# A change to a kernel

A Trainium2 kernel in Tile. Each change is traced through the code before it is run; then its result is given, and at the end why.

## The inputs

From the reference program:

~~~python
D_MODEL = 1024
BATCH = 1
SEQ = 1024
DEPTH = 1
CHUNK = 64
EPS = 1e-6
N_MOD = 6
D_HGRN = 512
D_S5 = 256
D_LRU = 256
D_MIX = D_HGRN + D_S5 + D_LRU
HGRN_HEADS = 4
HGRN_DK = D_HGRN // HGRN_HEADS
S5_GROUP = 16
S5_GROUPS = D_S5 // S5_GROUP
S5_STATE = 64
S5_DT_MIN = 0.001
S5_DT_MAX = 0.1
LRU_BLOCKS = 4
LRU_BLOCK = D_LRU // LRU_BLOCKS
CONV_W = 4
LRU_C = 8.0
PEER_HEADS = 8
N_KEYS = 128
N_EXPERTS = N_KEYS * N_KEYS
PEER_DQ = 256
PEER_TOPK = 16
PEER_BLOCK = 128
IN_COLS = 4 * D_HGRN + D_S5 + 2 * D_LRU
IN_SPLITS = (D_HGRN, 2 * D_HGRN, 3 * D_HGRN, 4 * D_HGRN, 4 * D_HGRN + D_S5, 4 * D_HGRN + D_S5 + D_LRU)
kernel_name = 'hybrid_hgrn2_s5_rglru_peer_adaln'
~~~

The reference program's inputs, by name, type and shape:

~~~text
x: float32 [1, 1024, 1024]
c: float32 [1, 1024]
w_mod: float32 [1, 1024, 6144]
b_mod: float32 [1, 6144]
g_mix: float32 [1, 1024]
w_in: float32 [1, 1024, 2816]
hgrn_lb_logits: float32 [1, 512]
s5_a_re: float32 [1, 16, 64]
s5_a_im: float32 [1, 16, 64]
s5_b_re: float32 [1, 16, 64, 16]
s5_b_im: float32 [1, 16, 64, 16]
s5_c_re: float32 [1, 16, 16, 64]
s5_c_im: float32 [1, 16, 16, 64]
s5_log_dt: float32 [1, 16]
s5_d: float32 [1, 256]
s5_w_glu: float32 [1, 256, 256]
s5_b_glu: float32 [1, 256]
lru_conv_w: float32 [1, 4, 256]
lru_conv_b: float32 [1, 256]
lru_w_a: float32 [1, 4, 64, 64]
lru_b_a: float32 [1, 256]
lru_w_x: float32 [1, 4, 64, 64]
lru_b_x: float32 [1, 256]
lru_lambda: float32 [1, 256]
g_branch: float32 [1, 1024]
w_out: float32 [1, 1024, 1024]
g_ffn: float32 [1, 1024]
peer_w_q: float32 [1, 1024, 2048]
peer_sub_keys: float32 [1, 2, 128, 128]
peer_u: float32 [1, 16384, 1024]
peer_v: float32 [1, 16384, 1024]
g_final: float32 [1024]
~~~

## The kernel

This version passes the check below. Parts that the changes do not touch are left out, as marked.

~~~python
from contextlib import ExitStack
from itertools import chain
import math
import concourse.bass as bass
import concourse.tile as tile
from concourse import mybir
from concourse._compat import with_exitstack
from concourse.masks import make_identity
F32 = mybir.dt.float32
I32 = mybir.dt.int32
U32 = mybir.dt.uint32
U8 = mybir.dt.uint8
F32R = mybir.dt.float32r
AF = mybir.ActivationFunctionType
OP = mybir.AluOpType
AX = mybir.AxisListType
SEQ = 1024
DM = 1024
KT = DM // 128
EPS = 1e-6
BLOCKS = [2, 2, 2, 2]
NTILE = SEQ // 128
DSET = [2,3,4,5]
ND = len(DSET) * 128
TBM = 256
GT = 16
GA = 8
AGB = 2
SB = 4
OB = 2
GK = 2
PS = 2
PW = 3
DEFER = ()
LM = 1
T4S = 4
S5G = ()
RTG = ()
RTS = ()
OHB = 1
GPRI = [0, 0, 500, 900]
SCP = 3
RSB = 2
PRI = 3000
UP = {}
SG = 8
SB4 = 4
WB = 8
NQ = 4
UHB = 2
UB = 3
WPB = 3
MV = (2, 0)
GT2 = 1
PORD = 1
PSTEP = 2
RF = 4
RB = 5
XO = [0, 0, 0, 0, 0]
XS = 1
XE = [0, 0, 0, 0]
PAD = 192
HRN = 2
EB = 3
PLAN = [("F", 0), ("P", 0, None), ("F", 1), ("F", 2), ("G", 4), ("P", None, 0), ("P", 1, None), ("F", 3), ("D",), ("R",), ("P", None, 1), ("P", 6, None), ("P", 7, 6), ("P", None, 7), ("E",)]
NH = 4
HP = 8
TOPK = 16
NS = HP * TOPK
NK = 128
CANDS = [(a, TOPK // (a + 1)) for a in range(TOPK)]
NCAND = sum(n for _, n in CANDS)
SEG8 = [((0, 8, 1), 0), ((8, 4, 1), 16), ((12, 2, 1), 24), ((14, 2, 1), 29), ((16, 1, 1), 33), ((17, 3, 2), 36)]
NC8 = 20
NEG = -3.0e38
COL_Q, COL_F, COL_I, COL_G, COL_U, COL_X, COL_Z = 0, 512, 1024, 1536, 2048, 2304, 2560
VECS = [("c", 8), ("b_mod", 48), ("g_mix", 8), ("g_branch", 8), ("g_ffn", 8), ("hgrn_lb_logits", 4),
        ("s5_d", 2), ("s5_b_glu", 2), ("lru_conv_b", 2), ("lru_b_a", 2), ("lru_b_x", 2),
        ("lru_lambda", 2), ("lru_conv_w", 8), ("s5_a_re", 8), ("s5_a_im", 8)]
@with_exitstack
def trunk(ctx, tc, x, c, w_mod, b_mod, g_mix, w_in, hgrn_lb_logits, s5_a_re, s5_a_im, s5_b_re, s5_b_im,
          s5_c_re, s5_c_im, s5_log_dt, s5_d, s5_w_glu, s5_b_glu, lru_conv_w, lru_conv_b,
          lru_w_a, lru_b_a, lru_w_x, lru_b_x, lru_lambda, g_branch, w_out, g_ffn,
          peer_w_q, peer_sub_keys, peer_u, peer_v, g_final, out):
    nc = tc.nc
    V, S, G, P_, D = nc.vector, nc.scalar, nc.gpsimd, nc.tensor, nc.sync
    src = {"c": c, "b_mod": b_mod, "g_mix": g_mix, "g_branch": g_branch, "g_ffn": g_ffn,
           "hgrn_lb_logits": hgrn_lb_logits, "s5_d": s5_d, "s5_b_glu": s5_b_glu, "lru_conv_b": lru_conv_b,
           "lru_b_a": lru_b_a, "lru_b_x": lru_b_x, "lru_lambda": lru_lambda, "lru_conv_w": lru_conv_w,
           "s5_a_re": s5_a_re, "s5_a_im": s5_a_im}
    x, w_mod, w_in, w_out, w_q = x[0], w_mod[0], w_in[0], w_out[0], peer_w_q[0]
    u_tab, v_tab, out = peer_u[0], peer_v[0], out[0]
    keep = ctx.enter_context(tc.tile_pool(name="keep", bufs=1))
    pk_ = ctx.enter_context(tc.tile_pool(name="pk", bufs=2))
    rp = ctx.enter_context(tc.tile_pool(name="rp", bufs=RF))
    rctx, fctx = ExitStack(), ExitStack()
    rows_, more, turn = [rp] * RF, [], [0]
    sm = rctx.enter_context(tc.tile_pool(name="sm", bufs=2))
    wp = rctx.enter_context(tc.tile_pool(name="wp", bufs=WPB))
    hp_ = rctx.enter_context(tc.tile_pool(name="hp", bufs=2))
    ps = fctx.enter_context(tc.tile_pool(name="ps", bufs=PS, space=bass.MemoryType.PSUM))
    pg_ = fctx.enter_context(tc.tile_pool(name="pg", bufs=GK, space=bass.MemoryType.PSUM))
    ph = fctx.enter_context(tc.tile_pool(name="ph", bufs=1, space=bass.MemoryType.PSUM))
    pw = fctx.enter_context(tc.tile_pool(name="pw", bufs=PW, space=bass.MemoryType.PSUM))
    const = fctx.enter_context(tc.tile_pool(name="const", bufs=1))
    pp = fctx.enter_context(tc.tile_pool(name="pp", bufs=1))
    t2 = fctx.enter_context(tc.tile_pool(name="t2", bufs=2))
    gp = fctx.enter_context(tc.tile_pool(name="gp", bufs=1))
    sfp = fctx.enter_context(tc.tile_pool(name="sf", bufs=2))
    def bank():
        return ps.tile([128, 512], F32, name="bank")
    def T4():
        return t2.tile([128, 1024], F32, name="s5", bufs=SB)
    def T2():
        return t2.tile([128, 512], F32, name="t2")
    def TS():
        return T4()[:, 0:512]
    def CS():
        return t2.tile([128, 2, TBM], F32, name="lr", bufs=4).rearrange("p a t -> p (a t)")
    def tile_n(pool, name, shape, n, **kw):
        return pool.tile([128] + shape[:-1] + [TBM], F32, name=name, **kw)[(slice(None),) * len(shape) + (slice(0, n),)]
    def mm(o, l, r, st, sp):
        P_.matmul(o, l, r, start=st, stop=sp)
    ident = keep.tile([128, 128], F32, name="ident")
    make_identity(nc, ident)
    ones = const.tile([128, 128], F32, name="ones")
    V.memset(ones, 1.0)
    epsc = keep.tile([128, 1], F32, name="epsc")
    V.memset(epsc, EPS)
    iof = keep.tile([128, 128], F32, name="iof")
    G.iota(iof, [[1, 128]], base=0, channel_multiplier=0, allow_small_or_imprecise_dtypes=True)
    rows = TS()[:, 0:128]
    V.memset(rows, 0.0)
    col = {}
    r0 = 0
    for nm, n in VECS:
        ap = src[nm]
        if nm == "lru_conv_w":
            ap = ap[0].rearrange("w (k p) -> (w k) p", p=128)
        elif nm in ("s5_a_re", "s5_a_im"):
            ap = ap[0].rearrange("(k two) s -> k (two s)", two=2)
        else:
            ap = ap.rearrange("o (k p) -> (o k) p", p=128)
        S.dma_start(out=rows[r0:r0 + n], in_=ap)
        col[nm] = r0
        r0 += n
    cols = const.tile([128, 128], F32, name="cols")
    b0 = bank()
    P_.transpose(b0[:, 0:128], rows, ident)
    V.tensor_copy(cols, b0[:, 0:128])
    def cv(nm, i=0, n=None):
        a = col[nm] + i
        return cols[:, a:a + (1 if n is None else n)]
    cond = const.tile([128, KT], F32, name="cond")
    S.activation(cond, cv("c", 0, 8), AF.Silu)
    mod = const.tile([128, 48], F32, name="mod")
    def load_w4(w, k0, c0):
        t = wp.tile([128, 4, 256], F32, name="w")
        D.dma_start(out=t, in_=w[k0 * 128:(k0 + 4) * 128, c0:c0 + 256].rearrange("(k p) n -> p k n", p=128))
        return t
    def load_w2(w, k0, c0):
        t = wp.tile([128, 2, 512], F32, name="w")
        D.dma_start(out=t, in_=w[k0 * 128:(k0 + 2) * 128, c0:c0 + 512].rearrange("(k p) n -> p k n", p=128))
        return t
    def mod_rows(a, nv):
        pm = bank()
        sv = None
        for k0 in range(0, KT, 2):
            w = load_w2(w_mod, k0, a * 128)
            for k in range(2):
                ck = cond[:, k0 + k:k0 + k + 1]
                if k0 + k < KT - nv:
                    mm(pm, ck.to_broadcast([128, 128]), w[:, k], k0 + k == 0, k0 + k == KT - 1)
                elif sv is None:
                    sv = T2()
                    V.tensor_scalar(sv, w[:, k], ck, None, op0=OP.mult)
                else:
                    V.scalar_tensor_tensor(sv, w[:, k], ck, sv, op0=OP.mult, op1=OP.add)
        if nv:
            mm(pm, ones, sv, False, True)
        return pm
    def mod_cols(a):
        pm = mod_rows(a, MV[0] if a < 16 else MV[1])
        for i in range(4):
            jk = TS()[:, 0:128]
            V.scalar_tensor_tensor(jk, pm[:, i * 128:i * 128 + 128], 1.0, ident, op0=OP.mult, op1=OP.mult,
                                   accum_out=mod[:, a + i:a + i + 1])
        V.tensor_tensor(mod[:, a:a + 4], mod[:, a:a + 4], cv("b_mod", a, 4), OP.add)
    gmod = const.tile([128, KT], F32, name="gmod")
    def load_x(t, q=D):
        xt = T4()
        q.dma_start(out=xt, in_=x[t * 128:(t + 1) * 128])
        return xt
    def rstd_rows(ss, n, p=""):
        sm_ = pk_ if p else sfp
        r = sm_.tile([128, 1], F32, name=p + "rs")
        S.activation(r, ss, AF.Sqrt, bias=epsc, scale=1.0 / n)
        r2 = sm_.tile([128, 1], F32, name=p + "rs2")
        V.reciprocal(r2, r)
        return r2
    def rstd_newton(ss, n, m=1):
        nw = pk_.tile([128, 3, 4], F32, name="nw")
        a, y, t = [nw[:, i, 0:m] for i in range(3)]
        V.tensor_scalar(a, ss, 1.0 / n, EPS, op0=OP.mult, op1=OP.add)
        V.tensor_single_scalar(t.bitcast(I32), a.bitcast(I32), 1, OP.arith_shift_right)
        V.tensor_scalar(y.bitcast(I32), t.bitcast(I32), -1.0, float(0x5F3759DF), op0=OP.mult, op1=OP.add)
        for _ in range(4):
            V.tensor_tensor(t, y, y, OP.mult)
            V.tensor_tensor(t, t, a, OP.mult)
            V.tensor_scalar(t, t, -0.5, 1.5, op0=OP.mult, op1=OP.add)
            V.tensor_tensor(y, y, t, OP.mult)
        return y
    def sumsq(xt, scr, p=""):
        ss = (pk_ if p else sfp).tile([128, 1], F32, name=p + "ss")
        S.activation(scr, xt, AF.Square, accum_out=ss)
        return ss
    lbt = const.tile([128, 4, 4], F32, name="lbt")
    lg = cv("hgrn_lb_logits", 0, 4)
    V.tensor_tensor(lbt[:, 0], lg, lg, OP.subtract)
    S.activation(lbt[:, 1], lbt[:, 0], AF.Exp)
    V.reciprocal(lbt[:, 2], lbt[:, 1])
    V.tensor_tensor(lbt[:, 3], lbt[:, 1], lbt[:, 2], OP.mult)
    lb = const.tile([128, 4], F32, name="lb")
    V.tensor_tensor(lb, lbt[:, 3], lbt[:, 3], OP.subtract)
    lb1 = const.tile([128, 4], F32, name="lb1")
    V.tensor_scalar(lb1, lb, -1.0, 1.0, op0=OP.mult, op1=OP.add)
    state = const.tile([128, NH, 128], F32, name="state")
    V.memset(state, 0.0)
    s5s = const.tile([128, 2, 8], F32, name="s5s")
    V.memset(s5s, 0.0)
    xc_tail = const.tile([128, 2, 3], F32, name="xc_tail")
    V.memset(xc_tail, 0.0)
    lru_h = const.tile([128, 2], F32, name="lru_h")
    V.memset(lru_h, 0.0)
    bcast = {}
    x1d = tc.dram_tile([SEQ, DM], F32, name="x1d")
    h2r = tc.dram_tile([SEQ, DM], F32, name="h2r")
    h2d = tc.dram_tile([128, KT, ND], F32, name="h2d")
    gd = tc.dram_tile([ND // GT, 128, NK, GT], F32, name="gd")
    gff = const.tile([128, KT], F32, name="gff")
    def bc_row(nm, a):
        t = (keep if nm == "gt2" else const).tile([128, DM], F32, name=nm)
        for half in range(2):
            hs = slice(half * 512, half * 512 + 512)
            c0 = a * 128 + half * 512
            br = T2()
            D.dma_start(out=br, in_=b_mod[:, c0:c0 + 512].to_broadcast([128, 512]))
            V.tensor_tensor(t[:, hs], mod_rows(a + 4 * half, MV[1]), br, OP.add)
            yield
        bcast[nm] = t
    def late_mod():
        yield from bc_row("gt1", 16)
        for a in (24, 28, 32, 36):
            mod_cols(a)
            yield
        V.scalar_tensor_tensor(gff, mod[:, 32:40], 1.0, cv("g_ffn", 0, 8), op0=OP.add, op1=OP.mult)
    def branch_norm(y, ks, n):
        TB = y[0].shape[-1]
        nt = TB // 128
        pb = bank()
        for i, k in enumerate(ks):
            s_ = TS()[:, 0:TB]
            S.activation(s_, y[k], AF.Square)
            for j in range(nt):
                P_.matmul(pb[:, j:j + 1], s_[:, j * 128:j * 128 + 128], ones[:, 0:1], start=i + j == 0,
                          stop=i == len(ks) - 1, skip_group_check=True)
        r = inv_rows(pb[:, 0:nt], n)
        for k in ks:
            V.scalar_tensor_tensor(y[k], y[k], cv("g_branch", k), r, op0=OP.mult, op1=OP.mult)
    def inv_rows(sums, n):
        nt = sums.shape[-1]
        rc_ = sfp.tile([128, 4], F32, name="rc")[:, 0:nt]
        S.activation(rc_, sums, AF.Sqrt, bias=epsc, scale=1.0 / n)
        V.reciprocal(rc_, rc_)
        r = bank()
        for j in range(nt):
            mm(r[:, j * 128:j * 128 + 128], rc_[:, j:j + 1].to_broadcast([128, 128]), ident, True, True)
        return r[:, 0:nt * 128]
    def norm_x(xt):
        xn = T4()
        r = rstd_rows(sumsq(xt, xn), DM)
        S.activation(xn, xt, AF.Copy, scale=r)
        return xn
    def norm_T(xn, hT, j, sc_, sh_):
        for half in range(2):
            bk = bank()
            for k in range(4):
                kk = 4 * half + k
                P_.transpose(bk[:, k * 128:k * 128 + 128], xn[:, kk * 128:kk * 128 + 128], ident)
            for k in range(4):
                kk = 4 * half + k
                S.activation(hT[:, kk, j * 128:j * 128 + 128], bk[:, k * 128:k * 128 + 128], AF.Identity,
                             bias=sh_[:, kk:kk + 1], scale=sc_[:, kk:kk + 1])
    later, side, later_done = [], [], [0]
    def front(t0, NT):
        TB = 128 * NT
# ... lines 297 to 303 left out
        def proj(c0):
            bk = bank()[:, 0:2 * TB].rearrange("p (i t) -> p i t", i=2)
            for k0 in (0, 4):
                w = load_w4(w_in, k0, c0)
                for i in range(2):
                    for k in range(4):
                        P_.matmul(bk[:, i], w[:, k, i * 128:i * 128 + 128], hT[:, k0 + k], start=k0 + i + k == 0,
                                  stop=k0 + k == KT - 1, skip_group_check=True)
            return bk
# ... lines 313 to 315 left out
        v = pp.tile([128, TBM // 128, 512], F32, name="v")
        u = tile_n(pp, "u", [2, TB], TB)
        xc = pp.tile([128, 2, TBM + 3], F32, name="xc")[:, :, 0:TB + 3]
        zg = tile_n(pp, "zg", [2, TB], TB)
        yield
        E_ = G if t0 in S5G else V
        def s5_parts():
# ... lines 323 to 334 left out
            for ri in range(2):
                pb = pw.tile([128, 512], F32, name="wq").rearrange("p (k n) -> p k n", k=8)[:, :, 0:n]
# ... lines 337 to 447 left out
        for cc in range(NT):
            sc_ = t2.tile([128, NH, 128], F32, name="scT", bufs=2)
            G.memset(sc_, 0.0)
            scT.append(sc_)
        def level(m):
# ... lines 453 to 456 left out
            for cc in range(NT):
                pk = pw.tile([128, 512], F32, name="wq")
# ... lines 459 to 466 left out
                def odd(a):
                    return a.rearrange("p (n e b) -> p n e b", e=2, b=b)[:, :, 1]
# ... lines 469 to 476 left out
        for m in range(7):
# ... lines 478 to 484 left out
            prn = sfp.tile([128, NH, TBM // (2 * bs)], F32, name=f"pr{m}", bufs=1)[:, :, 0:n]
# ... lines 486 to 549 left out
        for j in range(NT):
# ... lines 551 to 556 left out
            h2 = T4() if t0 + j + 1 < NTILE else hp_.tile([128, KT, TBM], F32, name="hT").rearrange("p k t -> p (k t)")[:, 0:DM]
# ... lines 558 to 565 left out
    def product_keys(t0, NT, h2T):
        TB = 128 * NT
        vals = [sm.tile([128, 16, TOPK], F32, name="vals", bufs=2) for _ in range(NT)]
        inds = [sm.tile([128, 16, TOPK], U32, name="inds", bufs=2) for _ in range(NT)]
        E_ = G if t0 in RTG else None if t0 in RTS else V
        rs = [(sm.tile([128, HP, TOPK], F32, name="best"), sm.tile([128, HP, TOPK], F32, name="ef")) for _ in range(NT)]
        eids = [None if t0 + j in DSET else pk_.tile([128, HP * TOPK], I32, name="eid", bufs=EB) for j in range(NT)]
        for hpi in range(2 * HP):
            if hpi % 2 == 0:
                bks = [pw.tile([128, 512], F32, name="wq") for _ in range(2)]
# ... lines 576 to 582 left out
            qT = sm.tile([128, TBM], F32, name="qT", bufs=2)[:, 0:TB]
# ... lines 584 to 587 left out
            if SCP:
                sc = sm.tile([128, TBM], F32, name="sc", bufs=SCP)[:, 0:TB]
# ... lines 590 to 608 left out
    def top16(vo, io, s_, n):
        rest = sm.tile([128, n], F32, name=f"rest{n}", bufs=RSB)
        V.max(vo[:, 0:8], s_)
        V.max_index(io[:, 0:8], vo[:, 0:8], s_)
        V.match_replace(rest, vo[:, 0:8], s_, NEG)
        V.max(vo[:, 8:16], rest)
        V.max_index(io[:, 8:16], vo[:, 8:16], rest)
    def route_part(vals, inds, E_, r, h0):
        hs, HH = slice(h0, h0 + 4), 4
        vv = vals[:, 2 * h0:2 * h0 + 8].rearrange("p (h e) k -> p h e k", e=2)
        fi = sm.tile([128, 8, TOPK], F32, name="fi", bufs=1)
# ... lines 620 to 622 left out
        cand = sm.tile([128, HH, NCAND], F32, name="cand", bufs=1)
        cidx = sm.tile([128, HH, NCAND], F32, name="cidx", bufs=2)
# ... lines 625 to 634 left out
        cid8 = sm.tile([128, HH, NC8], F32, name="cid8", bufs=2)
# ... lines 636 to 638 left out
        pos = sm.tile([128, HH, TOPK], U32, name="pos", bufs=1)
        for h in range(HH):
            top16(best[:, h0 + h], pos[:, h], cand[:, h], NCAND)
        pf = sm.tile([128, HH, TOPK], F32, name="pf", bufs=1)
        V.tensor_copy(pf, pos)
        if E_ is None:
            for h in range(HH):
                for k in range(TOPK):
                    io, ci, n = (io8, cid8, NC8) if k < 8 else (io50, cidx, NCAND)
                    jk = sm.tile([128, NCAND], F32, name="jk")
                    V.scalar_tensor_tensor(jk[:, 0:n], io, pf[:, h, k:k + 1], ci[:, h], op0=OP.is_equal, op1=OP.mult,
                                           accum_out=ef[:, h0 + h, k:k + 1])
            return
        for k0, hn, io, ci, n in ((0, 4, io8, cid8, NC8), (8, 2, io50, cidx, NCAND)):
            for h in range(0, HH, hn):
                sh = [128, hn, 8, n]
                oh = sm.tile([128, 2 * 8 * NCAND], F32, name="oh", bufs=OHB)[:, 0:hn * 8 * n]
                oh = oh.rearrange("p (h k c) -> p h k c", h=hn, k=8)
                V.tensor_tensor(oh, io.unsqueeze(1).unsqueeze(1).to_broadcast(sh),
                                pf[:, h:h + hn, k0:k0 + 8].unsqueeze(3).to_broadcast(sh), OP.is_equal)
                E_.tensor_tensor(oh, oh, ci[:, h:h + hn].unsqueeze(2).to_broadcast(sh), OP.mult)
                V.tensor_reduce(ef[:, h0 + h:h0 + h + hn, k0:k0 + 8], oh, AX.X, OP.add)
    def route(r, eid, j):
        dense = j is not None
        best, ef = r
        if dense:
            sc4 = sm.tile([128, 2 * 8 * NCAND], F32, name="oh", bufs=OHB)
            tf = sc4[:, 0:2 * NS].rearrange("p (a s) -> p a s", a=2)
            ti = sc4[:, 2 * NS:4 * NS].bitcast(I32).rearrange("p (a s) -> p a s", a=2)
            eid = sc4[:, 4 * NS:5 * NS].bitcast(I32)
            V.tensor_copy(eid, ef.rearrange("p h k -> p (h k)"))
            gate = sc4[:, 5 * NS:6 * NS].rearrange("p (h k) -> p h k", h=HP)
        else:
            gate = pk_.tile([128, HP, TOPK], F32, name="gate", bufs=EB)
        V.tensor_tensor(gate, best, best[:, :, 0:1].to_broadcast([128, HP, TOPK]), OP.subtract)
        S.activation(gate, gate, AF.Exp)
        gs = sm.tile([128, HP], F32, name="gs")
        V.tensor_reduce(gs, gate, AX.X, OP.add)
        V.reciprocal(gs, gs)
        V.tensor_tensor(gate, gate, gs.unsqueeze(2).to_broadcast([128, HP, TOPK]), OP.mult)
        if not dense:
            return eid, gate
        V.tensor_single_scalar(ti[:, 0], eid, 7, OP.arith_shift_right)
        V.tensor_single_scalar(ti[:, 1], eid, 127, OP.bitwise_and)
        V.tensor_copy(tf, ti)
        bk = ph.tile([128, 512], F32, name="rt").rearrange("p (a s) -> p a s", a=4)
        P_.transpose(bk[:, 0], tf[:, 0], ident)
        P_.transpose(bk[:, 1], tf[:, 1], ident)
        P_.transpose(bk[:, 2], gate.rearrange("p h k -> p (h k)"), ident)
        tT = gp.tile([128, 3, NS], F32, name="tT", bufs=len(DSET))
        S.copy(tT, bk[:, 0:3])
        return tT, None
    class Tok:
        pass
    def u_start(t, h2, eid, gate):
        o = Tok()
        o.t, o.h2, o.eid, o.gate = t, h2, eid, gate
        o.act = pk_.tile([128, NS], F32, name="act", bufs=3)
        if t not in DSET:
            o.h2 = pk_.tile([128, DM], F32, name="h2", bufs=1)
            S.dma_start(out=o.h2, in_=h2r[t * 128:(t + 1) * 128])
        return o
    def gates(j, tT):
        for c in range(128 // GT):
            stg = gp.tile([128, NK, GT], F32, name="stg", bufs=1)
            for q in range(GT // 4):
                pg = pg_.tile([128, 4, 128], F32, name="gk")
                oh = gp.tile([128, 2, 4, 128], F32, name="oh2", bufs=OB)
                t4 = slice(c * GT + q * 4, c * GT + q * 4 + 4)
                V.tensor_tensor(oh, iof.unsqueeze(1).unsqueeze(1).to_broadcast([128, 2, 4, 128]),
                                tT[:, 0:2, t4].unsqueeze(3).to_broadcast([128, 2, 4, 128]), OP.is_equal)
                for i in range(4):
                    t = c * GT + q * 4 + i
                    S.activation(oh[:, 0, i], oh[:, 0, i], AF.Copy, scale=tT[:, 2, t:t + 1])
                for i in range(4):
                    mm(pg[:, i], oh[:, 1, i], oh[:, 0, i], True, True)
                S.copy(stg[:, :, q * 4:q * 4 + 4].rearrange("p a t -> p t a"), pg)
            D.dma_start(out=gd[j * (128 // GT) + c], in_=stg)
    def dense():
        fctx.close()
        rctx.close()
        def pool(name, bufs=1, **kw):
            return ctx.enter_context(tc.tile_pool(name=name, bufs=bufs, **kw))
        nt = len(DSET)
        dgb = pool("dgb")
        if RB > RF:
            more.extend([pool("rq", RB - RF)] * (RB - RF))
        if PAD:
            pool("pad").tile([128, PAD], F32, name="pad")
        dv, dk, dw, dga, dh, dp = pool("dv", 2), pool("dk"), pool("dw"), pool("dga"), pool("dh"), pool("dp", 2)
        dpt, dpa, dpv = [pool(n, b, space=bass.MemoryType.PSUM) for n, b in (("dpt", 1), ("dpa", 2), ("dpv", 2))]
        acc = dk.tile([128, nt, DM], F32, name="acc")
        QW = DM // NQ
        hh = dh.tile([128, KT, ND], F32R, name="hh")
        hl = dh.tile([128, KT, ND], F32R, name="hl")
        hr = acc.rearrange("p j d -> p (j d)").rearrange("p (k t) -> p k t", k=KT)
        for k in range(KT):
            if k % HRN == 0:
                D.dma_start(out=hr[:, k:k + HRN], in_=h2d[:, k:k + HRN])
            S.copy(hh[:, k], hr[:, k])
            V.tensor_tensor(hl[:, k], hr[:, k], hh[:, k].bitcast(F32), OP.subtract)
        ws = []
        ss = dk.tile([128, nt, NQ], F32, name="ss")
        for g in range(NK):
            rs_ = slice(g * 128, g * 128 + 128)
            un = dp.tile([128, DM], F32, name="un", bufs=2)
            D.dma_start(out=un, in_=u_tab[rs_])
            if g % GA == 0:
                gt = (dga, dgb)[g // GA % 2].tile([128, ND // GT, GA, GT], F32, name="gt")
                D.dma_start(out=gt, in_=gd[:, :, g:g + GA].rearrange("c p a t -> p c a t"))
                if g + GA == NK:
                    xq = (dgb, dga)[g // GA % 2].tile([128, ND // GT, GA, GT], F32, name="gt")
                    xq = xq.rearrange("p c a t -> p (c a t)").rearrange("p (j d) -> p j d", j=nt)
                    for j, t in enumerate(DSET):
                        S.dma_start(out=xq[:, j], in_=x1d[t * 128:(t + 1) * 128])
            uh = dp.tile([128, KT, 128], F32R, name="uh", bufs=UHB)
            ul = dp.tile([128, KT, 128], F32R, name="ul", bufs=UHB)
            bk = dpt.tile([128, KT, 128], F32, name="T")
            for k in range(KT):
                P_.transpose(bk[:, k], un[:, k * 128:k * 128 + 128], ident)
            for half in range(2):
                S.copy(uh[:, 4 * half:4 * half + 4], bk[:, 4 * half:4 * half + 4])
            V.tensor_tensor(ul, bk, uh.bitcast(F32), OP.subtract)
            pA = dpa.tile([128, 512], F32, name="A")[:, 0:ND]
            for k in range(KT):
                mm(pA, uh[:, k], hh[:, k], k == 0, False)
                mm(pA, uh[:, k], hl[:, k], False, False)
            for k in range(KT):
                mm(pA, ul[:, k], hh[:, k], False, k == KT - 1)
            ag = dp.tile([128, ND], F32, name="ag", bufs=AGB)
            S.activation(ag, pA, AF.Gelu_apprx_tanh)
            if g + 1 == NK:
                S.activation(ss[:, 0, 0:1], epsc, AF.Sqrt)
                gfin = dp.tile([128, DM], F32, name="un", bufs=2)
                S.dma_start(out=gfin, in_=g_final.rearrange("(o d) -> o d", o=1).to_broadcast([128, DM]))
            agv = ag.rearrange("p (c t) -> p c t", t=GT)
            V.tensor_tensor(agv, agv, gt[:, :, g % GA], OP.mult)
            w = dw.tile([128, 2, ND], F32R, name="w", bufs=WB)
            S.copy(w[:, 0], ag)
            V.tensor_tensor(w[:, 1], ag, w[:, 0].bitcast(F32), OP.subtract)
            ws.append(w)
            if g + 4 == NK:
                for j in range(nt):
                    V.tensor_tensor(acc[:, j], acc[:, j], bcast["gt2"], OP.mult)
                    V.tensor_tensor(acc[:, j], acc[:, j], xq[:, j], OP.add)
            if len(ws) < SG:
                continue
            g0 = g + 1 - SG
            for qd in range(NQ):
                qs = slice(qd * QW, qd * QW + QW)
                pv = dpv.tile([128, nt, QW], F32, name="V")
                for e0 in range(0, SG, SB4):
                    vn = dv.tile([128, SB4, QW], F32, name="vn", bufs=UB)
                    r0 = (g0 + e0) * 128
                    D.dma_start(out=vn, in_=v_tab[r0:r0 + SB4 * 128, qs].rearrange("(e p) d -> p e d", p=128))
                    vh = dv.tile([128, SB4, QW], F32R, name="vh")
                    S.copy(vh, vn)
                    vl = dv.tile([128, SB4, QW], F32R, name="vl")
                    V.tensor_tensor(vl, vn, vh.bitcast(F32), OP.subtract)
                    for j in range(nt):
                        js = slice(j * 128, j * 128 + 128)
                        for e in range(SB4):
                            w = ws[e0 + e]
                            first, last = e0 + e == 0, e0 + e == SG - 1
                            for i, (l, r) in enumerate(((w[:, 0, js], vh), (w[:, 1, js], vh), (w[:, 0, js], vl))):
                                P_.matmul(pv[:, j], l, r[:, e], start=first and i == 0 and j % 2 == 0, stop=last and i == 2,
                                          skip_group_check=True)
                a = acc[:, :, qs]
                if g0 == 0:
                    V.tensor_copy(a, pv)
                    continue
                if g + 1 < NK:
                    V.tensor_tensor(a, a, pv, OP.add)
                    continue
                for j0 in range(0, nt, 2):
                    a, p2 = acc[:, j0:j0 + 2, qs], pv[:, j0:j0 + 2]
                    V.tensor_tensor(p2, p2, bcast["gt2"][:, qs].unsqueeze(1).to_broadcast([128, 2, QW]), OP.mult)
                    V.tensor_tensor(a, a, p2, OP.add)
                    for j in range(j0, j0 + 2):
                        jk = dp.tile([128, ND], F32, name="ag", bufs=AGB)[:, 0:QW]
                        S.activation(jk, acc[:, j, qs], AF.Square, accum_out=ss[:, j, qd:qd + 1])
                    V.tensor_tensor(a, a, gfin[:, qs].unsqueeze(1).to_broadcast([128, 2, QW]), OP.mult)
            ws = []
        dense.end = acc, ss
    def dense_end():
        acc, ss = dense.end
        st = pk_.tile([128, 4], F32, name="st")
        V.tensor_reduce(st, ss, AX.X, OP.add)
        r = pk_.tile([128, 4], F32, name="st")
        S.activation(r, st, AF.Sqrt, bias=epsc, scale=1.0 / DM)
        V.reciprocal(r, r)
        for j, t in enumerate(DSET):
            if j % 2:
                S.activation(acc[:, j], acc[:, j], AF.Copy, scale=r[:, j:j + 1])
            else:
                V.tensor_scalar(acc[:, j], acc[:, j], r[:, j:j + 1], None, op0=OP.mult)
            (S if j % 2 else D).dma_start(out=out[t * 128:(t + 1) * 128], in_=acc[:, j])
    def row():
        turn[0] += 1
        return rows_[turn[0] % len(rows_)].tile([128, DM], F32, name="row")
    def u_slot(o, k):
        ur = row()
        G.indirect_dma_start(out=ur, out_offset=None, in_=u_tab,
                             in_offset=bass.IndirectOffsetOnAxis(ap=o.eid[:, k:k + 1], axis=0))
        if o.t in UP and k % UP[o.t] == 1:
            G.tensor_tensor(ur, ur, o.h2, OP.mult)
            S.activation(ur, ur, AF.Copy, accum_out=o.act[:, k:k + 1])
        else:
            V.scalar_tensor_tensor(ur, ur, 1.0, o.h2, op0=OP.mult, op1=OP.mult, accum_out=o.act[:, k:k + 1])
    def v_start(o):
        o.wgt = pk_.tile([128, NS], F32, name="wgt")
        S.activation(o.wgt, o.act, AF.Gelu_apprx_tanh)
        V.tensor_tensor(o.wgt, o.wgt, o.gate.rearrange("p h k -> p (h k)"), OP.mult)
        o.fin = pk_.tile([128, DM], F32, name="fin", bufs=1)
    def v_slot(o, k):
        vr = row()
        G.indirect_dma_start(out=vr, out_offset=None, in_=v_tab,
                             in_offset=bass.IndirectOffsetOnAxis(ap=o.eid[:, k:k + 1], axis=0))
        if k == 0:
            V.tensor_scalar(o.fin, vr, o.wgt[:, k:k + 1], None, op0=OP.mult)
        else:
            V.scalar_tensor_tensor(o.fin, vr, o.wgt[:, k:k + 1], o.fin, op0=OP.mult, op1=OP.add)
    def v_end(o):
        t, tmp = o.t, o.fin
        V.tensor_tensor(tmp, tmp, bcast["gt2"], OP.mult)
        finish(t, tmp, row)
    def finish(t, tmp, row):
        xt, gfin = row(), row()
        S.dma_start(out=gfin, in_=g_final.rearrange("(o d) -> o d", o=1).to_broadcast([128, DM]))
        S.dma_start(out=xt, in_=x1d[t * 128:(t + 1) * 128])
        V.tensor_tensor(tmp, tmp, xt, OP.add)
        r = rstd_newton(sumsq(tmp, xt, "f"), DM)
        V.scalar_tensor_tensor(tmp, tmp, r, gfin, op0=OP.mult, op1=OP.mult)
        S.dma_start(out=out[t * 128:(t + 1) * 128], in_=tmp)
    blocks, t0 = [], 0
    for n in BLOCKS:
        blocks.append((t0, n))
        t0 += n
    toks = {}
    def drain(side):
        for g in side:
            for _ in g:
                pass
        side.clear()
    def run_front(b):
        t0, n = blocks[b]
        if b == 0:
            side.append(late_mod())
        for h2T in ahead.pop():
            pass
        drain(side)
        if b + 1 < len(blocks):
            ahead.append(front(*blocks[b + 1]))
        steps = 0
        for i, _ in enumerate(product_keys(t0, n, h2T)):
            while ahead and i >= XO[b] and steps < min(XE[b], (i + 1 - XO[b]) * XS):
                next(ahead[0])
                steps += 1
        if b == GT2:
            for _ in bc_row("gt2", 40):
                pass
    def phase(tu, tv, k0=0, k1=NS):
        at = tc.cur_priority
        tc.cur_priority = at + PRI
        slots(tu, tv, k0, k1)
        tc.cur_priority = at + (tc.cur_priority - at - PRI)
    def slots(tu, tv, k0, k1):
        o = v = None
        if tu is not None:
            o = toks[tu] = u_start(*toks[tu])
        if tv is not None:
            v = toks[tv]
            if k0 == 0:
                v_start(v)
        for k in range(k0, k1):
            if o is not None:
                u_slot(o, k)
            if v is not None:
                v_slot(v, k)
        if v is not None and k1 == NS:
            v_end(v)
    head = front(*blocks[0])
    ahead = [head]
    next(head)
    for a in (0, 4, 8, 12):
        mod_cols(a)
    V.scalar_tensor_tensor(gmod, mod[:, 8:16], 1.0, cv("g_mix", 0, 8), op0=OP.add, op1=OP.mult)
    next(head)
    it_ = CS()[:, 0:128].bitcast(I32)
    G.iota(it_, [[1, 128]], base=0, channel_multiplier=0)
    is_ = CS()[:, 0:128].bitcast(I32)
    G.iota(is_, [[0, 128]], base=0, channel_multiplier=1)
    xr_ = CS()[:, 0:128].bitcast(I32)
    V.tensor_tensor(xr_, it_, is_, OP.bitwise_xor)
    sf = CS()[:, 0:128]
    V.tensor_tensor(sf, it_, is_, OP.is_ge)
    xf = CS()[:, 0:128]
    V.tensor_copy(xf, xr_)
    xm = CS()[:, 0:128]
    V.scalar_tensor_tensor(xm, xf, 1.0, sf, op0=OP.add, op1=OP.mult)
    masks = const.tile([128, 8, 128], U8, name="masks")
    lo, hi = CS()[:, 0:128], None
    V.tensor_single_scalar(masks[:, 0], xm, 1.0, OP.is_equal)
    for m in range(7):
        b = 1 << m
        V.tensor_single_scalar(lo, xm, float(b + 1), OP.is_ge)
        V.scalar_tensor_tensor(masks[:, m + 1], xm, float(2 * b + 1), lo, op0=OP.is_lt, op1=OP.mult)
    bd = const.tile([128, 4, 128], F32, name="bd")
    V.memset(bd, 0.0)
    for q in range(2):
        for e in range(2):
            S.dma_start(out=bd[64 * e:64 * e + 64, q, 64 * e:64 * e + 64], in_=lru_w_a[0, 2 * q + e])
            S.dma_start(out=bd[64 * e:64 * e + 64, 2 + q, 64 * e:64 * e + 64], in_=lru_w_x[0, 2 * q + e])
    sp = const.tile([128, 8, 2], F32, name="sp")
    lam = cv("lru_lambda", 0, 2)
    S.activation(sp[:, 0], lam, AF.Abs)
    S.activation(sp[:, 1], sp[:, 0], AF.Exp, scale=-1.0)
    V.tensor_scalar(sp[:, 2], sp[:, 1], 1.0, None, op0=OP.add)
    S.activation(sp[:, 3], sp[:, 2], AF.Ln)
    V.tensor_scalar(sp[:, 4], sp[:, 2], -1.0, 1e-30, op0=OP.add, op1=OP.max)
    V.reciprocal(sp[:, 5], sp[:, 4])
    V.tensor_tensor(sp[:, 5], sp[:, 5], sp[:, 3], OP.mult)
    V.tensor_tensor(sp[:, 5], sp[:, 5], sp[:, 1], OP.mult)
    V.tensor_single_scalar(sp[:, 6], sp[:, 2], 1.0, OP.is_equal)
    V.tensor_tensor(sp[:, 6], sp[:, 6], sp[:, 1], OP.mult)
    V.tensor_tensor(sp[:, 5], sp[:, 5], sp[:, 6], OP.add)
    V.tensor_scalar(sp[:, 7], lam, -1.0, 0.0, op0=OP.mult, op1=OP.max)
    V.tensor_tensor(sp[:, 7], sp[:, 7], sp[:, 5], OP.add)
    spp = const.tile([128, 2], F32, name="spp")
    spn = const.tile([128, 2], F32, name="spn")
    V.tensor_scalar(spp, sp[:, 7], 8.0, None, op0=OP.mult)
    V.tensor_scalar(spn, sp[:, 7], -8.0, None, op0=OP.mult)
    CW = [6.28125, 0.0019350051879882812, 3.0199159819567e-07]
    MAGIC = 12582912.0
    PI = 3.1415925
    def reduce_angle(a, n, tmp):
        V.tensor_scalar(tmp, a, 1.0 / (2.0 * math.pi), MAGIC, op0=OP.mult, op1=OP.add)
        V.tensor_scalar(tmp, tmp, MAGIC, None, op0=OP.subtract)
        for k in CW:
            V.scalar_tensor_tensor(a, tmp, -k, a, op0=OP.mult, op1=OP.add)
        V.tensor_scalar(a, a, PI, -PI, op0=OP.min, op1=OP.max)
    halfpi = const.tile([128, 1], F32, name="halfpi")
    V.memset(halfpi, math.pi / 2)
    def sincos(s_out, c_out, a, tmp):
        S.activation(s_out, a, AF.Sin)
        S.activation(tmp, a, AF.Abs)
        S.activation(c_out, tmp, AF.Sin, bias=halfpi, scale=-1.0)
    ld = const.tile([8, 2], F32, name="ld")
    S.dma_start(out=ld, in_=s5_log_dt.rearrange("o (k two) -> (o k) two", two=2))
    ldx = CS()[0:8, 0:128].rearrange("p (a b) -> p a b", a=2)
    V.tensor_copy(ldx, ld.unsqueeze(2).to_broadcast([8, 2, 64]))
    b1 = pg_.tile([128, 4, 128], F32, name="gk").rearrange("p a s -> p (a s)")
    P_.transpose(b1[:, 0:8], ldx.rearrange("k a b -> k (a b)"), ident[0:8, 0:8])
    z5 = const.tile([128, 16, 8], F32, name="z5")
    dtc, lre, lim, mag, th, sn, cs, tq, abr, abi, den, nr, zr_, zi_, ta, tb_ = [z5[:, i] for i in range(16)]
    S.activation(dtc, b1[:, 0:8], AF.Exp)
    V.tensor_single_scalar(lre, cv("s5_a_re", 0, 8), -1e-4, OP.min)
    V.tensor_copy(lim, cv("s5_a_im", 0, 8))
    V.tensor_tensor(mag, lre, dtc, OP.mult)
    S.activation(mag, mag, AF.Exp)
    V.tensor_tensor(th, lim, dtc, OP.mult)
    reduce_angle(th, 8, tq)
    sincos(sn, cs, th, tq)
    V.tensor_tensor(abr, mag, cs, OP.mult)
    V.tensor_tensor(abi, mag, sn, OP.mult)
    V.tensor_tensor(den, lre, lre, OP.mult)
    V.tensor_tensor(ta, lim, lim, OP.mult)
    V.tensor_tensor(den, den, ta, OP.add)
    V.reciprocal(den, den)
    V.tensor_scalar(nr, abr, 1.0, None, op0=OP.subtract)
    V.tensor_tensor(zr_, nr, lre, OP.mult)
    V.tensor_tensor(ta, abi, lim, OP.mult)
    V.tensor_tensor(zr_, zr_, ta, OP.add)
    V.tensor_tensor(zr_, zr_, den, OP.mult)
    V.tensor_tensor(zi_, abi, lre, OP.mult)
    V.tensor_tensor(ta, nr, lim, OP.mult)
    V.tensor_tensor(zi_, zi_, ta, OP.subtract)
    V.tensor_tensor(zi_, zi_, den, OP.mult)
    pwr = const.tile([128, T4S + 1, 2, 8], F32, name="pwr")
    V.memset(pwr[:, 0, 0], 1.0)
    V.memset(pwr[:, 0, 1], 0.0)
    V.tensor_copy(pwr[:, 1, 0], abr)
    V.tensor_copy(pwr[:, 1, 1], abi)
    for e in range(2, T4S + 1):
        pr_, pi_ = pwr[:, e - 1, 0], pwr[:, e - 1, 1]
        V.tensor_tensor(ta, pr_, abr, OP.mult)
        V.tensor_tensor(tb_, pi_, abi, OP.mult)
        V.tensor_tensor(pwr[:, e, 0], ta, tb_, OP.subtract)
        V.tensor_tensor(ta, pr_, abi, OP.mult)
        V.tensor_tensor(tb_, pi_, abr, OP.mult)
        V.tensor_tensor(pwr[:, e, 1], ta, tb_, OP.add)
    mT = const.tile([128, 8], F32, name="mT")
    thT = const.tile([128, 8], F32, name="thT")
    V.tensor_tensor(ta, lre, dtc, OP.mult)
    S.activation(mT, ta, AF.Exp, scale=float(T4S))
    V.tensor_scalar(thT, th, float(T4S), None, op0=OP.mult)
    bw = CS()[:, 0:512].rearrange("p (i k c) -> p i k c", i=4, c=16)
    bre, bim, zbr, zbi = bw[:, 0], bw[:, 1], bw[:, 2], bw[:, 3]
    for t, a in ((bre, s5_b_re), (bim, s5_b_im)):
        S.dma_start(out=t, in_=a[0].rearrange("(k two) s c -> (two s) k c", two=2))
    tm = CS()[:, 0:256].rearrange("p (i k c) -> p i k c", i=2, c=16)
    def cmul(o_re, o_im, a_re, a_im, f_re, f_im, t_):
        V.tensor_tensor(t_, a_im, f_im, OP.mult)
        V.tensor_tensor(o_re, a_re, f_re, OP.mult)
        V.tensor_tensor(o_re, o_re, t_, OP.subtract)
        V.tensor_tensor(t_, a_im, f_re, OP.mult)
        V.tensor_tensor(o_im, a_re, f_im, OP.mult)
        V.tensor_tensor(o_im, o_im, t_, OP.add)
    def c16(a):
        return a.unsqueeze(2).to_broadcast([128, 8, 16])
    cmul(zbr, zbi, bre, bim, c16(zr_), c16(zi_), tm[:, 0])
    par = const.tile([128, 2], F32, name="par")
# ... lines 1051 to 1057 left out
    for ri, a in ((0, s5_c_re), (1, s5_c_im)):
# ... lines 1059 to 1063 left out
        bb = pg_.tile([128, 4, 128], F32, name="gk").rearrange("p a s -> p (a s)")
# ... lines 1065 to 1067 left out
    bP = const.tile([128, 2, 8, 128], F32, name="bP")
    cP = const.tile([128, 2, 8, 128], F32, name="cP")
    toep = const.tile([128, 8, 128], F32, name="toep")
# ... lines 1071 to 1081 left out
    for ri in range(2):
        for k0 in (0, 4):
            bb = pg_.tile([128, 4, 128], F32, name="gk")
# ... lines 1085 to 1099 left out
    for k in range(8):
        bb = pg_.tile([128, 4, 128], F32, name="gk")[:, 0]
# ... lines 1102 to 1110 left out
    bb = pg_.tile([128, 4, 128], F32, name="gk")[:, 0]
    P_.transpose(bb[:, 0:8], drx.rearrange("k j c -> k (j c)"), ident[0:8, 0:8])
    dcol = const.tile([128, 8], F32, name="dcol")
# ... lines 1114 to 1116 left out
    NST = TBM // T4S
    dec = const.tile([128, 8, NST], F32, name="dec")
# ... lines 1119 to 1121 left out
    G.iota(tau, [[1, NST]], base=1, channel_multiplier=0, allow_small_or_imprecise_dtypes=True)
    rotc = const.tile([128, 8, NST], F32, name="rotc")
    rots = const.tile([128, 8, NST], F32, name="rots")
# ... lines 1125 to 1130 left out
    wglu = const.tile([128, 2, 256], F32, name="wglu")
    S.dma_start(out=wglu, in_=s5_w_glu[0].rearrange("(k p) n -> p k n", p=128))
    skT = sm.tile([128, 2, 128], F32, name="skT", bufs=1)
    sk = CS()[:, 0:256].rearrange("p (a d) -> p a d", a=2)
    S.dma_start(out=sk, in_=peer_sub_keys[0].rearrange("a k d -> k a d"))
    bb = pg_.tile([128, 4, 128], F32, name="gk").rearrange("p a s -> p (a s)")
# ... lines 1137 to 1139 left out
    io8 = sm.tile([128, NC8], F32, name="io8", bufs=1)
    for (o, n, d), p0 in SEG8:
        G.iota(io8[:, o:o + n], [[d, n]], base=p0, channel_multiplier=0, allow_small_or_imprecise_dtypes=True)
    io50 = sm.tile([128, NCAND], F32, name="io50", bufs=1)
    G.iota(io50, [[1, NCAND]], base=0, channel_multiplier=0, allow_small_or_imprecise_dtypes=True)
    next(head)
    for step in PLAN:
        if step[0] == "F":
            run_front(step[1])
# ... lines 1149 to 1163 left out
_INS = ['x', 'c', 'w_mod', 'b_mod', 'g_mix', 'w_in', 'hgrn_lb_logits', 's5_a_re', 's5_a_im', 's5_b_re', 's5_b_im',
# ... lines 1165 to 1167 left out
_OUTS = [((1, 1024, 1024), 'float32')]
def kernel(**inputs):
# ... lines 1170 to 1176 left out
    for name in _INS:
        a = _np.ascontiguousarray(inputs[name])
        arrays[f"in_{name}_dram"] = a
        args.append(nc.dram_tensor(f"in_{name}_dram", a.shape, _mybir.dt.from_np(a.dtype), kind="ExternalInput").ap())
    for i, (shape, dtype) in enumerate(_OUTS):
        dt = _mybir.dt.from_np(_np.dtype(dtype))
        args.append(nc.dram_tensor(f"out_{i}_dram", shape, dt, kind="ExternalOutput").ap())
# ... lines 1184 to 1189 left out
~~~

## The check

Each version is built for the chip and then run in the instruction-level simulator with its race detector on. The run must end, and the outputs must be finite and agree with the reference within bounds. A version can fail by a data race, a semaphore race, a deadlock, NaN or inf, wrong values, a read of memory that it has not written, or a refusal by the build. The simulator fills memory that was never written with NaN and refuses most reads of bytes that still belong to an earlier tile. Tile gives a tile its slot at its first write; tiles of one tag take their slots in the order in which the code first writes them, while other ready work may be reordered; a deadlock over slots is found when the kernel is built.

## Change 1, to the kernel above

~~~diff
--- before.py
+++ after.py
@@ -59,14 +59,14 @@
 XO = [0, 0, 0, 0, 0]
 XS = 1
 XE = [0, 0, 0, 0]
-PAD = 192
+PAD = 0
 HRN = 2
-EB = 3
-PLAN = [("F", 0), ("P", 0, None), ("F", 1), ("F", 2), ("G", 4), ("P", None, 0), ("P", 1, None), ("F", 3), ("D",), ("R",), ("P", None, 1), ("P", 6, None), ("P", 7, 6), ("P", None, 7), ("E",)]
+EB = 4
 NH = 4
 HP = 8
 TOPK = 16
 NS = HP * TOPK
+PLAN = [("F", 0), ("P", 0, None), ("F", 1), ("F", 2), ("G", 4), ("P", None, 0, 0, 64), ("P", 1, None), ("F", 3), ("D",), ("R",), ("P", None, 0, 64, NS), ("P", None, 1), ("P", 6, None), ("P", 7, 6), ("P", None, 7), ("E",)]
 NK = 128
 CANDS = [(a, TOPK // (a + 1)) for a in range(TOPK)]
 NCAND = sum(n for _, n in CANDS)
@@ -846,7 +846,7 @@
         else:
             V.scalar_tensor_tensor(ur, ur, 1.0, o.h2, op0=OP.mult, op1=OP.mult, accum_out=o.act[:, k:k + 1])
     def v_start(o):
-        o.wgt = pk_.tile([128, NS], F32, name="wgt")
+        o.wgt = pk_.tile([128, NS], F32, name="wgt", bufs=1)
         S.activation(o.wgt, o.act, AF.Gelu_apprx_tanh)
         V.tensor_tensor(o.wgt, o.wgt, o.gate.rearrange("p h k -> p (h k)"), OP.mult)
         o.fin = pk_.tile([128, DM], F32, name="fin", bufs=1)
~~~

### Trace

1. The hunks in order.
 - `PAD` goes 192 -> 0: it gates the pool "pad", 192*4 = 768 B per partition in the dense stage.
 - `EB` goes 3 -> 4: tags "eid" and "gate" in `pk_`, 512 B a slot each.
 - `PLAN` moves below `NS`; the V pass of tile 0 becomes slots 0..63 before `("P", 1, None)` and slots 64..127 after `("R",)`.
 - "wgt" in `pk_` goes from 2 slots to 1.

2. Name order. `PLAN` now uses `NS`, built from `HP * TOPK` = 128 on the line just above. The lines between its old and new places are plain constants that do not read `PLAN`. This closes.

3. Do five-element steps reach `phase` properly? Its signature is `def phase(tu, tv, k0=0, k1=NS)`, and it passes `k0, k1` to `slots`. The dispatch line for "P" is left out; the verdict cannot rest on it. By the printed signature, the two steps give (None, 0, 0, 64) and (None, 0, 64, 128).

4. The split loop by hand.
 - First part: `v = toks[0]`, a `Tok` since `toks[tu] = u_start(*toks[tu])` ran in `("P", 0, None)`. `k0 == 0` calls `v_start`, which writes `wgt` and names `fin`. At k=0 `V.tensor_scalar(o.fin, ...)` writes fin; k=1..63 accumulate. `k1 == NS` is false, so there is no `v_end`.
 - Second part: k0 = 64 skips `v_start`; k=64 takes the `else` arm and adds onto `o.fin`; k=127 is last; then `v_end`.
 - All 128 slots run once, in the same order. Is `o.fin` still the same object? It hangs on the Tok, and `tu` is None in both parts, so no new Tok is made. Closed.

5. Does anything take fin's single slot between the parts? "fin" is named only in `v_start`. Between the parts stand `("P", 1, None)`, F 3, D and R; the P step calls only `u_start` and `u_slot`. The next `v_start` is `("P", None, 1)`, after `v_end` of tile 0. No cycle on "fin".

6. "wgt" with one slot: could two be live? Writers go 0, 1, 6, 7. Tile 0's last read is `o.wgt[:, k:k + 1]` at k=127, traced before `v_start` of tile 1. In `("P", 7, 6)` only tile 6 uses wgt; tile 7's comes in the following step. Tile 1's write waits on tile 0's reads, which need nothing from tile 1. Closed.

7. "eid" now lives longer. Tiles outside `DSET` are 0, 1, 6, 7: four in all. Tile 0's eid is read by the gathers at slots 64..127, after F 3 writes eids 6 and 7. Three slots would make eid 7 wait on eid 0, with dense work behind F 3; four slots give each its own. "gate" likewise has four. "act" has 3: tile 0's is read for the last time in `v_start`, before F 3; tiles 0, 1, 6 fill them and 7 takes 0's. "h2" has one slot, used 0, 1, 6, 7, and the V pass never reads it. Closed.

8. Does the later half touch memory closed by `dense`? It uses `eid`, `wgt`, `fin`, `fss`, `nw` (pool `pk_`), rows from `rp` or `rq`, `bcast["gt2"]` from `keep`, and DRAM `v_tab`, `x1d`, `g_final` and `out`. `fctx.close()` and `rctx.close()` free none of `pk_`, `rp`, `keep`; `rq` is opened in `dense` on `ctx`. gt2 is written at block 1. Row tiles are written and consumed within one slot, or within `finish`. The body of R is left out. Ordering follows the traced accesses.

9. Dense space in bytes per partition. keep 5152; `pk_`: nw 128, fss 64, eid 2048, gate 2048, act 1536, h2 4096, wgt 512, fin 4096, st 64 = 14592; rp 16384; dgb 16384; rq 4096; dv 12288+16384 = 28672; dk 16448; dw 32768; dga 16384; dh 32768; dp 8192+16384+4096 = 28672. Sum 212320. The Trainium skill gives about 208 KiB usable: about 500 B remain. Before, it was 212320 - 512 + 768 = 212576. So the dense stage shrinks by 256 B.

10. Front space grows by 512 B (+1024 - 512) with no pad to offset. Printed tiles give about 196.7 KB; tiles in left-out lines of `front` prevent a full total. The growth is small; some risk remains.

11. Does removing pad expose unwritten bytes? The pad tile is never read; it only shifts addresses of later pools. Reuse of freed front memory is tracked by Tile, and each dense tile is written before it is read. Closed.

12. Weighing: no printed line gives a fault. The riskiest new access is the read-modify-write of `o.fin` at k=64 after the dense stage, closed by `k == 0` writing it and by "fin" being named only in `v_start`. The residue is front space and the unseen dispatch. A pass is forecast.

Verdict before the run: it passes the check (chance of passing: 86 in 100).

### Result

The version passed the check.

## Why change 1 passed

A near version deadlocked:

~~~text
DeadlockException: Deadlock detected!
Tile eid_10010 (needed by I-10382, InstTensorCopy from kernel.py::599) is waiting for a slot of tag 'eid' (without tag= or offset=, a tile's tag is its name) of pool 'pk' (bufs=3); all of that tag's slots are held by eid_10009, eid_1760, eid_1761.
Tile h2_25666 (needed by I-25667, InstDMACopy from kernel.py::699) is waiting for a slot of tag 'h2' (without tag= or offset=, a tile's tag is its name) of pool 'pk' (bufs=1); all of that tag's slots are held by h2_25023.
[cut]
~~~

From that version to this one:

~~~diff
--- before.py
+++ after.py
@@ -60,7 +60,7 @@
 XS = 1
 XE = [0, 0, 0, 0]
-PAD = 192
+PAD = 0
 HRN = 2
-EB = 3
+EB = 4
 NH = 4
 HP = 8
@@ -847,5 +847,5 @@
             V.scalar_tensor_tensor(ur, ur, 1.0, o.h2, op0=OP.mult, op1=OP.mult, accum_out=o.act[:, k:k + 1])
     def v_start(o):
-        o.wgt = pk_.tile([128, NS], F32, name="wgt")
+        o.wgt = pk_.tile([128, NS], F32, name="wgt", bufs=1)
         S.activation(o.wgt, o.act, AF.Gelu_apprx_tanh)
         V.tensor_tensor(o.wgt, o.wgt, o.gate.rearrange("p h k -> p (h k)"), OP.mult)
~~~

The place most likely to break is tag `eid`. `pk_.tile([128, HP * TOPK], I32, name="eid", bufs=EB)` is made for every tile outside `DSET`: 0, 1, 6 and 7. The split `PLAN` leaves tile 0's gathers for slots 64..127 after `("R",)`, and they read `o.eid[:, k:k + 1]`. Tile 1's V pass also comes after `("R",)`. So when `("F", 3)` writes the eids of tiles 6 and 7, those of tiles 0 and 1 are still held: four live tiles.

The near version has the same split and `EB = 3`. Its message says `eid_10010` waits while `eid_10009`, `eid_1760` and `eid_1761` hold all slots; by trace order these are likely tiles 7, 6, 0 and 1. The held slots go free only after work traced behind the dense stage, and that work likely needs the front's memory, which the blocked copy keeps busy. The `h2` line is likely a consequence of this. The build stopped, so nothing reached a chip.

`EB = 4` gives each eid its own slot. In the dense stage the other edits pay for it: `PAD = 0` frees 768 B, one `wgt` slot frees 512 B, and the added eid and gate take 1024 B.

The rule, from the message: a tile waits while its tag's slots are all held.

The trace in hindsight. The forecast was right, and step 7 decided it: four eids outside `DSET`, and three slots would make tile 7 wait on tile 0. That step left the return path of the cycle at "dense work behind F 3"; the message does not spell it out either.

The dense sum in step 9 recounts to 212320 B, and 212576 B before. Step 12 ranked `o.fin` as the riskiest access; the near run broke at `eid` with three slots, which step 7 had named.

Step 3 rested on the left-out dispatch and step 8 on the left-out body of R. Step 10's "about 196.7 KB" had no sum shown and left-out tiles beneath it. The pass settles that the front fits and that the run was correct with the five-element steps.

To carry over. When part of a pass is moved behind a later stage, count the tiles of each tag its remaining slots still read, add those that other passes behind that stage still read and those the later stage writes, and compare with `bufs`.
